# A change to a kernel

A Trainium2 kernel in raw Bass. Each change is traced through the code before it is run; then its result is given, and at the end why.

## The inputs

From the reference program:

~~~python
D_MODEL = 1024
BATCH = 1
SEQ = 512
DEPTH = 1
C_CONV = 512
CONV_WIDTH = 31
RW_HEADS = 8
RW_HEAD_DIM = 64
RW_WIDTH = RW_HEADS * RW_HEAD_DIM
LORA_W = 32
LORA_A = 32
LORA_G = 96
N_BRANCH = 2
PK_HEADS = 8
PK_DIM = 256
PK_HALF = PK_DIM // 2
N_KEYS = 128
N_EXPERTS = N_KEYS * N_KEYS
PK_TOPK = 16
EXPERT_BLOCK = 128
NORM_EPS = 1e-6
LN_EPS = 1e-5
GN_EPS = 64e-5
COL_CONV = 2 * C_CONV
COL_RKV = 3 * RW_WIDTH
COL_LORA = LORA_W + LORA_A + LORA_G
COL_GATE = N_BRANCH * D_MODEL
D_IN = COL_CONV + COL_RKV + COL_LORA + COL_GATE
kernel_name = 'hybrid_conv_rwkv7_peer_block'
_drawn_inputs = setup_inputs
def setup_inputs(seed: int = 0) -> dict:
    key = jax.random.key(seed)
    ks = jax.random.split(key, 40)
    f32 = jnp.float32
    L = DEPTH
    def nrm(k, shape, std):
        return jax.random.normal(k, shape, f32) * std
    def ones_noise(k, shape, base=1.0):
        return base + 0.05 * jax.random.normal(k, shape, f32)
    return {
        'x': jax.random.normal(ks[0], (BATCH, SEQ, D_MODEL), f32),
        'norm_mix_g': ones_noise(ks[1], (L, D_MODEL)),
        'w_in': nrm(ks[2], (L, D_MODEL, D_IN), D_MODEL ** -0.5),
        'conv_dw': nrm(ks[3], (L, CONV_WIDTH, C_CONV), CONV_WIDTH ** -0.5),
        'conv_dw_b': nrm(ks[4], (L, C_CONV), 0.02),
        'conv_ln_g': ones_noise(ks[5], (L, C_CONV)),
        'conv_ln_b': nrm(ks[6], (L, C_CONV), 0.02),
        'conv_pw': nrm(ks[7], (L, C_CONV, D_MODEL), C_CONV ** -0.5),
        'conv_pw_b': nrm(ks[8], (L, D_MODEL), 0.02),
        'rw_mu': jax.random.uniform(ks[9], (L, COL_RKV + COL_LORA), f32),
        'rw_w0': jax.random.uniform(ks[10], (L, RW_WIDTH), f32, -5.0, -1.0),
        'rw_w2': nrm(ks[11], (L, LORA_W, RW_WIDTH), 0.3 * LORA_W ** -0.5),
        'rw_a0': nrm(ks[12], (L, RW_WIDTH), 0.1),
        'rw_a2': nrm(ks[13], (L, LORA_A, RW_WIDTH), LORA_A ** -0.5),
        'rw_g2': nrm(ks[14], (L, LORA_G, RW_WIDTH), LORA_G ** -0.5),
        'rw_k_k': ones_noise(ks[15], (L, RW_WIDTH), 0.85),
        'rw_k_a': ones_noise(ks[16], (L, RW_WIDTH)),
        'rw_r_k': nrm(ks[17], (L, RW_HEADS, RW_HEAD_DIM), 0.1),
        'rw_gn_g': ones_noise(ks[18], (L, RW_WIDTH)),
        'rw_gn_b': nrm(ks[19], (L, RW_WIDTH), 0.02),
        'rw_w_o': nrm(ks[20], (L, RW_WIDTH, D_MODEL), RW_WIDTH ** -0.5),
        'w_out': nrm(ks[21], (L, D_MODEL, D_MODEL), D_MODEL ** -0.5),
        'norm_ffn_g': ones_noise(ks[22], (L, D_MODEL)),
        'peer_wq': nrm(ks[23], (L, D_MODEL, PK_HEADS * PK_DIM), D_MODEL ** -0.5),
        'peer_keys': nrm(ks[24], (L, PK_HEADS, 2, N_KEYS, PK_HALF), PK_HALF ** -0.5),
        'peer_u': nrm(ks[25], (L, N_EXPERTS, D_MODEL), D_MODEL ** -0.5),
        'peer_v': nrm(ks[26], (L, N_EXPERTS, D_MODEL), 0.25),
        'norm_f_g': ones_noise(ks[27], (D_MODEL,)),
    }
def setup_inputs(seed=0):
    import zlib
    import numpy as np
    out = dict(_drawn_inputs(seed))
    spreads = {}
    factors = {'conv_dw_b': 3.136,
     'conv_ln_b': 4.842,
     'conv_pw_b': 3.677,
     'rw_w2': 5.589,
     'rw_a0': 3.529,
     'rw_k_k': 12.095,
     'rw_gn_g': 3.119,
     'rw_gn_b': 15.329,
     'conv_ln_g': 3.101,
     'norm_ffn_g': 3.207}
    for name, (base, spread) in spreads.items():
        noise = np.random.default_rng([zlib.crc32(name.encode()), seed]).standard_normal(out[name].shape)
        drawn = base * np.exp(spread * noise) if base else spread * noise
        out[name] = __import__('jax').numpy.asarray(drawn.astype(out[name].dtype))
    for name, factor in factors.items():
        out[name] = (out[name] * factor).astype(out[name].dtype)
    return out
~~~

## The kernel

This version passes the check below. Parts that the changes do not touch are left out, as marked.

~~~python
from contextlib import ExitStack
import numpy as np
import concourse.bass as bass
from concourse import mybir
F32 = mybir.dt.float32
F32R = mybir.dt.float32r
U32 = mybir.dt.uint32
U16 = mybir.dt.uint16
ALU = mybir.AluOpType
ACT = mybir.ActivationFunctionType
AX = mybir.AxisListType
P = 128
D, T = 1024, 512
DC = D // P
# ... lines 15 to 17 left out
CHUNK = 64
TT = T // P
LW, LA, LG = 32, 32, 96
PKH, TOPK, NK = 8, 16, 128
NORM_EPS, LN_EPS, GN_EPS = 1e-6, 1e-5, 64e-5
C_ID, C_M1024, C_M512, C_HEAD1, C_CENTER, C_IOTA = range(6)
# ... lines 24 to 38 left out
KRV = "krv"
DECAY = float(np.exp(-0.5))
G = 4
PRE = 2
NG = NK // G
DT = TT - 1
TD = DT * P
# ... lines 46 to 61 stand in the diff
    sml = at("sml", 3, [P, NSMALL, HD])
    sel = at("sel", 5.5, [P, CB, HEADS])
# ... lines 64 to 138 left out
    h2H = at("h2H", 93, [P, DC, T], F32R)
    h2L = at("h2L", 109, [P, DC, T], F32R)
# ... lines 141 to 147 left out
    h2f = at("h2f", 173, [P, DC, T])
# ... lines 149 to 153 left out
    best = at("best", 181, [P, TT, PKH, TOPK])
# ... lines 155 to 159 left out
    ee = at("ee", 172, [P, TT, 2, P])
    gsum = at("gsum", 186, [P, TT, PKH])
    et = at("et", 76, [P, 3, TD])
    e2s = at("e2s", 186.75, [P, 2 * T_W])
    oh2 = at("oh2", 60, [P, 4, 4, P])
    rh = at("rh", 68, [P, 4, 4, P])
    wst = at("wst", 125, [P, 2, NK, T_W])
    uraw = at("uraw", 12, [P, G, DC, P])
    uH = at("uH", 28, [P, 2, DC, P], F32R)
    uL = at("uL", 36, [P, 2, DC, P], F32R)
# ... lines 170 to 184 stand in the diff
    spa = at("spa", 186.375, [P, SR])
    ssq = at("ssq", 186.5, [P, TT])
# ... lines 187 to 191 left out
    def C(i):
        return cst[:, i, :]
# ... lines 194 to 205 left out
        return a.rearrange("p (q c) n -> p q c n", q=2)
    def by_chunk(a, t):
# ... lines 208 to 215 stand in the diff
        flips = [frm(hd) ^ to(hd) for hd in range(HEADS)]
        out = {}
# ... lines 218 to 233 left out
    with ExitStack() as ctx:
        def sem(name):
            return ctx.enter_context(nc.semaphore(name))
        units = [ctx.enter_context(nc.psum_tensor(f"unit{i}", [P, 2, 512], F32)) for i in range(4)]
        bank = [units[i // 2][:, i % 2, :] for i in range(8)]
        filled = [sem(f"bank{i}_filled") for i in range(8)]
        taken = [sem(f"bank{i}_taken") for i in range(8)]
# ... lines 241 to 251 left out
        h_new, h_high, h_split = sem("h_new"), sem("h_high"), sem("h_split")
# ... lines 253 to 275 left out
        wst_stored = [sem(f"wst{i}_stored") for i in range(2)]
        u_loaded = [sem(f"u{i}_loaded") for i in range(G)]
        v_loaded = [sem(f"v{i}_loaded") for i in range(G)]
        wg_loaded = [sem(f"wg{i}_loaded") for i in range(2)]
        uh_ready, ul_ready, scores_done, gelu_ready = (sem(n) for n in [
            "uh_ready", "ul_ready", "scores_done", "gelu_ready"])
# ... lines 282 to 285 left out
        idx_ready, gf_loaded = sem("idx_ready"), sem("gf_loaded")
        row_loaded = [sem(f"row{k}_loaded") for k in range(SR)]
# ... lines 288 to 293 stand in the diff
            return [slice(0, 512), slice(512, D)] if t == DT - 1 else [slice(0, D)]
        def wait_low(eng, q, g):
            mine = [x for x in range(G) if (x in POOL_V) == (g in POOL_V)]
            eng.wait_ge(vl_pool if g in POOL_V else vl_dve, len(mine) * q + mine.index(g) + 1)
        def wait_filled(eng, name):
            eng.wait_ge(filled[turn[name][0]], turn[name][1])
        def wait_taken(eng, name):
            eng.wait_ge(taken[turn[name][0]], turn[name][2])
        def fill_sem(name):
            return filled[turn[name][0]]
        def take_sem(name):
            return taken[turn[name][0]]
        def ps(name):
            return bank[turn[name][0]]
# ... lines 308 to 310 left out
        def _(pe):
            def begin(name, b):
                if takes[b]:
                    pe.wait_ge(taken[b], takes[b])
                fills[b] += 1
                takes[b] += 1
                turn[name] = (b, fills[b], takes[b])
                return bank[b]
            ring = [0]
# ... lines 320 to 333 left out
            def mm(out, lhsT, rhs, start=True, stop=True):
                return pe.matmul(out, lhsT, rhs, start=start, stop=stop, skip_group_check=True)
# ... lines 336 to 352 left out
            def project(name, b, n, xH, xL, parts=None):
                o = begin(name, b)
                high_then_low(o, n, xH, xL, 0, 3 * DC, parts).then_inc(fill_sem(name), 1)
            def mean_square(name, b, total, nth):
                o = begin(name, b)
                pe.wait_ge(sum_grown, (nth + 1) * DC)
                mm(o[:, :], C(C_M1024), total[:, :]).then_inc(filled[b], 1)
            def piece(n, k0, k1):
                o = begin(f"w{n}", 6 + n % 2) if k0 == 0 else bank[6 + n % 2]
                last = high_then_low(o, n, hH, hL, k0, k1)
                if k1 == 3 * DC:
                    last.then_inc(fill_sem(f"w{n}"), 1)
# ... lines 365 to 381 left out
            last.then_inc(fill_sem("ms1"), 1)
# ... lines 383 to 391 left out
            for c in range(DC):
                pe.wait_ge(h_high, c + 1)
# ... lines 394 to 398 left out
            last_a.then_inc(fill_sem("lora_a"), 1)
            last_b.then_inc(fill_sem("lora_b"), 1)
# ... lines 401 to 407 left out
            def key_norms(n, k0, k1):
                u = begin_unit("knorm")
                pe.wait_ge(kk_squared, CB)
                def one(t, i):
                    last = mm(u[:, 0, t * HEADS:(t + 1) * HEADS], sqk[:, i, tile(t)], sel[:, i, :],
                              t == 0 and i == 0, t == TT - 1 and i == CB - 1)
                    if (t, i) == (TT - 1, CB - 1):
                        last.then_inc(fill_sem("knorm"), 1)
# ... lines 416 to 422 left out
            def low_rank(t):
# ... lines 424 to 428 left out
                last_w.then_inc(fill_sem(f"zw{t}"), 1)
# ... lines 430 to 734 left out
            for d in range(DC):
                n = W_P + d
                pe.wait_ge(wh_ready, n + 1)
                for name, b, c0, xH, xL, ready, per in ((f"pw{d}", 2 * (d % 2), 0, cyH, cyL, cy_ready, 1),
# ... lines 739 to 748 left out
                    last.then_inc(fill_sem(name), 1)
            for d in range(DC):
                project(f"wout{d}", 4 + d % 2, W_OUT + d, mixH, mixL, None if d else mix_ready)
            def key_scores(m):
# ... lines 753 to 757 left out
                last.then_inc(fill_sem(f"sc{m}"), 1)
# ... lines 759 to 765 left out
            o = begin("rt", 5)
            for t in range(TT):
                last = mm(o[:, t:t + 1], rs2[:, tile(t)], C(C_ID)[:, 0:1], t == 0, t == TT - 1)
# ... lines 769 to 774 stand in the diff
                last.then_inc(fill_sem(f"ht{k}"), 1)
            for k in range(2):
                o = begin(f"xs{k}", 3 * k)
                for c in range(DC // 2):
                    last = pe.transpose(o[:, c * P:(c + 1) * P], x1[:, 4 * k + c, TD:], C(C_ID))
                last.then_inc(fill_sem(f"xs{k}"), 1)
            def scores(n, s, quarter=None):
                for k in range(3 * DC) if quarter is None else range(6 * quarter, 6 * quarter + 6):
                    if k == 0:
                        pe.wait_ge(uh_ready, n + 1)
                        pe.wait_ge(gelu_ready, n + 1)
                    if k == 2 * DC:
                        pe.wait_ge(ul_ready, n + 1)
# ... lines 788 to 794 stand in the diff
                pe.wait_ge(taken[b], takes[b])
            pe.wait_ge(h_split, 2 * DC)
# ... lines 797 to 799 left out
            def across(name, b, src):
                o = begin(name, b)
                for t in range(DT):
                    last = pe.transpose(o[:, tile(t)], src(t), C(C_ID))
                last.then_inc(fill_sem(name), 1)
# ... lines 805 to 831 left out
            for t in range(DT):
                for c in range(DC):
                    last = pe.matmul(acc[t][:, c // 4, (c % 4) * P:(c % 4 + 1) * P], x1[:, c, tile(t)], C(C_ID),
                                     start=c % 4 == 0, stop=False, is_transpose=True, skip_group_check=True)
            last.then_inc(acc_begun, 1)
            pe.sem_inc(unit_done, G)
            def unit(q, g, final=False):
# ... lines 839 to 847 stand in the diff
                    last.then_inc(unit_done, 1)
            def group(q, more):
                for g in range(G):
                    unit(q, g, not more and g == G - 1)
                    if more and g % 2:
                        scores(NPRE + 2 * (q + 1) + g // 2, g // 2)
            scores(NPRE, 0)
# ... lines 855 to 861 left out
        def _(sp):
# ... lines 863 to 877 left out
            with sp.Fori(1, NW // WRAW) as i:
                for s in range(WRAW):
                    sp.wait_ge(wl_ready, WRAW * i + s - WRAW + 1)
                    sp.dma_start(wraw[:, s, :, :], wall[bass.ds(WRAW * i + s, 1)].rearrange(
                        "o p c n -> p (o c) n")).then_inc(w_loaded[s], 16)
            def load_u(row, slot):
                src = uT[row] if isinstance(row, int) else uT[bass.ds(row, 1)].rearrange("o p c n -> p (o c) n")
                sp.dma_start(uraw[:, slot, :, :], src).then_inc(u_loaded[slot], 16)
            def pre_row(i, j):
                return 2 * G * i + G * (j // 2) + j % 2
# ... lines 888 to 894 stand in the diff
            def store_g(n, s):
                sp.wait_ge(gelu_ready, n + 3)
                dst = g_dram[n] if isinstance(n, int) else g_dram[bass.ds(n, 1)].rearrange("n p t -> p (n t)")
                sp.dma_start(dst, ge[:, s, :]).then_inc(g_stored[s], 16)
# ... lines 899 to 904 left out
                    load_u(pre_row(i + 1, j), j)
                    store_g(4 * i + j, j % 2)
# ... lines 907 to 912 stand in the diff
                    sp.wait_ge(ul_ready, n + 1)
                    load_u(G * (j // 2) + PRE + j % 2 if last else pre_row(PRE_T // 4 + i + 1, j), j)
                    if last and j == 3:
                        first_wg()
# ... lines 917 to 931 stand in the diff
            with sp.Fori(0, WI - 1) as i:
                beside_w(i, False)
            beside_w(WI - 1, True)
            for i in range(2):
                sp.wait_ge(wst_stored[i], 16 * NTB // 2)
                sp.wait_ge(g_stored[i], 16 * NPRE // 2)
            load_wg(1, 1)
            def group_loads(q, par, more):
                if more:
                    for s in range(2):
                        sp.wait_ge(ul_ready, NPRE + 2 * q + s + 1)
                        load_u(G * (q + 2) + PRE + s, 2 * par + s)
                for g in range(G):
                    if g == G - 1 and more:
                        sp.wait_ge(act_ready, G * q + 2 * G)
# ... lines 947 to 953 left out
            sp.wait_ge(scores_done, NK)
# ... lines 955 to 961 left out
        def _(act):
            def fn(out, in_, f, **kw):
                return act.activation(out, in_, f, **kw)
# ... lines 965 to 972 left out
            def split_h(n):
# ... lines 974 to 978 left out
                fn(wH[:, n % WSPL, :, :], wraw[:, n % WRAW, :, :], ACT.Copy).then_inc(wh_ready, 1)
# ... lines 980 to 986 left out
            fn(wloH[:, :, :], wlo[:, :, :], ACT.Copy).then_inc(wloh_ready, 1)
            wait_filled(act, "ms1")
            act.wait_ge(s_first, 32)
            fn(root4[:, :], ps("ms1")[:, 0:TT], ACT.Sqrt, bias=vc("eps", 0)).then_inc(take_sem("ms1"), 1)
            split_h(0)
            split_h(1)
            for c in range(DC):
                act.wait_ge(h_new, c + 1)
                fn(hH[:, c, :], h[:, c, :], ACT.Copy).then_inc(h_high, 1)
            for name, dst, n, col in (("lora_a", lwa, LW + LA, 12), ("lora_b", lgs, LG, 13)):
                wait_filled(act, name)
                fn(dst[0:n, :], ps(name)[0:n, :], ACT.Copy, scale=omu[0:n, col:col + 1]).then_inc(lora_part, 1)
# ... lines 999 to 1028 left out
            for n in range(W_CONV):
                wait_filled(act, f"w{n}")
                dst = {"k": k_in, "r": r_in, "v": v_in}[KRV[n // CB]]
                fn(dst[:, n % CB, :], ps(f"w{n}")[:, :], ACT.Copy, scale=omu[:, n:n + 1]).then_inc(lerp_part, 1)
# ... lines 1033 to 1047 left out
            def after_fill(n):
                wait_filled(act, f"w{n}")
                if n >= W_GATE:
# ... lines 1051 to 1053 left out
                    fn(gst[:, k % 2, :], ps(f"w{n}")[:, :], ACT.Sigmoid).then_inc(take_sem(f"w{n}"), 1)
                elif n % 2 == 0:
                    if n > W_CONV:
                        wait_taken(act, f"w{n - 1}")
                    fn(sgb[:, :], ps(f"w{n}")[:, :], ACT.Sigmoid).then_inc(take_sem(f"w{n}"), 1)
                split_h(n + 2)
            def token_copies(t):
                s = t % 2
                for k, (name, dst) in enumerate((("nktT", nm[s][:, :, 0:HD]), ("vT", v_tok[s][:, :, :]),
                                                 ("beT", bm[s][:, :, 0:HD]), ("keT", ke_tok[s][:, :, :]))):
                    wait_filled(act, f"{name}{t}")
                    fn(heads(dst), pu(f"{name}{t}")[:, k % 2, :].rearrange("p (c q n) -> p q c n", q=2, n=HD),
                       ACT.Copy).then_inc(take_sem(f"{name}{t}"), 1)
# ... lines 1067 to 1081 left out
            def solved_copy(t):
                wait_filled(act, f"WS{t}")
                fn(ws[t % 2][:, :, :].rearrange("p a b -> p (a b)"), pu(f"WS{t}")[:, :, :].rearrange("p a b -> p (a b)"),
                   ACT.Copy).then_inc(take_sem(f"WS{t}"), 1)
            def input_copies(t):
                wait_filled(act, f"Y{t}")
                fn(bst[t % 2][:, :, :, :].rearrange("p a b c -> p a (b c)"), pu(f"B{t}")[:, :, 0:256],
                   ACT.Copy).then_inc(take_sem(f"B{t}"), 1)
                wait_taken(act, f"rk{t}")
                fn(by_chunk(yt, t), pu(f"Y{t}")[:, :, 256:].rearrange("p q (c n) -> p q c n", n=CHUNK),
                   ACT.Copy).then_inc(take_sem(f"Y{t}"), 1)
# ... lines 1093 to 1097 left out
            def centred(t):
# ... lines 1099 to 1103 left out
                fn(yt[:, :, tile(t)], src, ACT.Copy).then_inc(take_sem(f"gc{t}"), 1)
# ... lines 1105 to 1108 left out
            def o_split(t):
                wait_taken(act, f"gg{t}")
                fn(oH[:, :, tile(t)], yt[:, :, tile(t)], ACT.Copy).then_inc(o_high, 1)
# ... lines 1112 to 1193 left out
            for i in range(CB):
                act.wait_ge(cy_swish, i + 1)
                fn(cyH[:, i, :], cy[:, i, :], ACT.Copy).then_inc(cy_high, 1)
# ... lines 1197 to 1199 left out
            for d in range(DC):
# ... lines 1201 to 1203 left out
                fn(mixH[:, d, :], mm_[:, d % 2, :], ACT.Copy).then_inc(mix_high, 1)
            for d in range(DC):
# ... lines 1206 to 1208 left out
                fn(xgH[:, d, :], x1[:, d, :], ACT.Copy, scale=vc("gffn", d)).then_inc(xg_high, 1)
# ... lines 1210 to 1212 left out
            for m in range(2 * PKH):
# ... lines 1214 to 1216 left out
                fn(qt[:, m % 2, :], ps(f"q{m}")[:, :], ACT.Copy).then_inc(take_sem(f"q{m}"), 1)
                split_h(W_Q + m + 2)
                if m == 0:
                    wait_filled(act, "ms2")
# ... lines 1221 to 1233 stand in the diff
                    wait_filled(act, f"{name}{k}")
                    fn(dst[:, k * 512:(k + 1) * 512], ps(f"{name}{k}")[:, :], ACT.Copy).then_inc(
                        take_sem(f"{name}{k}"), 1)
            def u_high(n, lap, slot):
                act.wait_ge(u_loaded[slot], 16 * lap + 16)
                if not (isinstance(n, int) and n < 2):
                    act.wait_ge(scores_done, n - 1)
# ... lines 1241 to 1247 stand in the diff
            for j in range(2):
                ahead(0, 0, j)
# ... lines 1250 to 1261 left out
            def across_copy(j, name):
                wait_filled(act, name)
                fn(et[:, j, :], ps(name)[:, 0:TD], ACT.Copy).then_inc(take_sem(name), 1)
# ... lines 1265 to 1280 left out
            def w_batches(i, j):
                for b in range(4):
                    act.wait_ge(wmm_done, 4 + 16 * i + 4 * j + b + 1)
                    o = 4 * (4 * (j % 2) + b)
                    fn(wst[:, j // 2, :, o:o + 4].rearrange("p e t -> p t e"),
                       bank[6 + b % 2][:, :].rearrange("p (t e) -> p t e", t=4), ACT.Copy).then_inc(wst_ready, 1)
# ... lines 1287 to 1298 left out
            def a_high(q, g):
                act.wait_ge(act_ready, G * q + g + 1 + G)
                act.wait_ge(unit_done, G * q + g + 1)
                fn(aH[:, g, :], af[:, g % 2, :], ACT.Copy).then_inc(ah_ready, 1)
            def v_high(q, g):
                act.wait_ge(v_loaded[g], 16 * q + 16)
                act.wait_ge(unit_done, G * q + g + 1)
                fn(vH[:, g, :], vraw[:, g, :], ACT.Copy).then_inc(vh_ready, 1)
            def own_gelu(q, s):
                act.wait_ge(act_ready, G * q + s + 3)
                gelu(NPRE + 2 * q + s, s)
            def sparse_gelu(i):
                act.wait_ge(row_used, 2 * SR * i + SR)
                fn(spg[:, :], spd[:, :], ACT.Gelu).then_inc(sp_gelu, 1)
            for s in range(2):
                act.wait_ge(g_stored[s], 16 * NPRE // 2)
# ... lines 1315 to 1337 left out
            def square_sum(n, t, src):
                if n:
                    act.wait_ge(squared, n)
                fn(sqj[:, :], src, ACT.Square, accum_out=ssq[:, t:t + 1]).then_inc(squared, 1)
                act.wait_ge(squared, n + 1)
                fn(rsf[:, t:t + 1], ssq[:, t:t + 1], ACT.Sqrt, bias=vc("eps", 0), scale=1.0 / D).then_inc(rooted, 1)
            act.wait_ge(row_used, P * 2)
            square_sum(0, DT, accs[:, :])
            for t in range(DT):
                act.wait_ge(tile_done, t + 1)
                square_sum(t + 1, t, acc[t][:, :, :].rearrange("p a b -> p (a b)"))
        @block.vector
        def _(dve):
            count = [0]
            def tick(ins):
                count[0] += 1
                ins.then_inc(dve_order, 1)
                return count[0]
            def after(mark=None):
                dve.wait_ge(dve_order, mark or count[0])
            tt, tsc, stt = dve.tensor_tensor, dve.tensor_scalar, dve.scalar_tensor_tensor
# ... lines 1359 to 1368 left out
            def grow_sum(nth, total, sqt, c):
                dve.wait_ge(sq_ready, nth * DC + c + 1)
                if c:
                    dve.wait_ge(sum_grown, nth * DC + c)
                    tt(total[:, :], total[:, :], sqt[:, c % 2, :], ALU.add).then_inc(sum_grown, 1)
                else:
                    dve.tensor_copy(total[:, :], sqt[:, 0, :]).then_inc(sum_grown, 1)
            dve.wait_ge(sq_ready, 2)
            tt(rs[:, :], sq[:, 0, :], sq[:, 1, :], ALU.add).then_inc(sum_grown, 2)
            for c in range(2, DC):
                dve.wait_ge(sq_ready, c + 1)
                dve.wait_ge(sum_grown, c)
                tt(rs[:, :], rs[:, :], sq[:, c, :], ALU.add).then_inc(sum_grown, 1)
# ... lines 1382 to 1387 left out
            for c in range(DC + 1):
                if c < DC:
                    stt(h[:, c, :], xin[:, c, :], vc("gmix", c), bank[3][:, :], ALU.mult, ALU.mult).then_inc(h_new, 1)
                if c:
                    dve.wait_ge(h_high, c)
# ... lines 1393 to 1396 left out
            def lerp(name, dst, n, mu, part, nth, done):
                dve.wait_ge(part, nth)
                stt(dst[:, 1:], ps(name)[0:n, 0:T - 1], mu, dst[:, 1:], ALU.mult, ALU.add).then_inc(done, 1)
# ... lines 1400 to 1410 left out
            def key_unit(t):
                dve.wait_ge(affine_ready, t + 1)
                wait_filled(dve, f"knb{t}")
                stt(flat(kn[:, :, :]), flat(kn[:, :, :]), -1.0, pu(f"knb{t}")[:, 0, :], ALU.mult, ALU.mult).then_inc(
# ... lines 1415 to 1443 left out
            for n in range(W_CONV):
                dst = {"k": k_in, "r": r_in, "v": v_in}[KRV[n // CB]]
                lerp(f"w{n}", dst[:, n % CB, :], P, vc("mu", n), lerp_part, n + 1, take_sem(f"w{n}"))
# ... lines 1447 to 1477 left out
            def after_fill(n):
                if n < W_GATE and n % 2:
# ... lines 1480 to 1482 left out
                    tt(glu[:, i, TAPS - 1:], ps(f"w{n}")[:, :], sgb[:, :], ALU.mult).then_inc(take_sem(f"w{n}"), 1)
# ... lines 1484 to 1539 left out
            def state_added(t):
                wait_filled(dve, f"SR{t}")
                wait_taken(dve, f"Y{t}")
                if t:
                    dst, src = yt[:, :, tile(t)], pu(f"SR{t}")[:, 0, :].rearrange("p (c n) -> p c n", n=P)
                else:
                    dst = yt[:, :, CHUNK:P]
# ... lines 1547 to 1694 left out
            for d in range(DC):
# ... lines 1696 to 1699 left out
                stt(ma[:, :], ps(f"pw{d}")[:, :], vc("pwb", d), sga[:, d % 2, :], ALU.add, ALU.mult).then_inc(
                    take_sem(f"pw{d}"), 1)
                wait_filled(dve, f"wo{d}")
                tt(mb[:, :], ps(f"wo{d}")[:, :], sgw[:, d % 2, :], ALU.mult).then_inc(take_sem(f"wo{d}"), 1)
# ... lines 1704 to 1707 left out
                tt(mm_[:, d % 2, :], ma[:, :], mb[:, :], ALU.add).then_inc(mixed, 1)
                split_l(W_P + d + 2)
                mix_low(d)
            for d in range(DC):
                dve.wait_ge(xr_loaded, 16)
                wait_filled(dve, f"wout{d}")
                tt(x1[:, d, :], ps(f"wout{d}")[:, :], x1[:, d, :], ALU.add).then_inc(take_sem(f"wout{d}"), 1)
# ... lines 1715 to 1717 left out
                stt(xgL[:, d, :], x1[:, d, :], vc("gffn", d), xgH[:, d, :], ALU.mult, ALU.subtract).then_inc(xg_split, 1)
# ... lines 1719 to 1726 left out
            for m in range(2 * PKH):
                if m < DC:
                    stt(h2f[:, m, :], x1[:, m, :], vc("gffn", m), rs2[:, :], ALU.mult, ALU.mult).then_inc(h_new, 1)
# ... lines 1730 to 1750 left out
            rows = best[:, :, :, :].rearrange(hk)
            flat_sum = gsum[:, :, :].rearrange("p a b -> p (a b)")
            def gates_below_best():
                tick(dve.tensor_copy(gsum[:, :, :], best[:, :, :, 0]))
                after()
                tt(rows, rows, bc(flat_sum, TOPK), ALU.subtract).then_inc(best_sub, 1)
            def gates_divided():
                dve.wait_ge(best_exp, 1)
                tick(dve.tensor_reduce(flat_sum, rows, AX.X, ALU.add))
                after()
                tick(dve.reciprocal(flat_sum, flat_sum))
                after()
# ... lines 1763 to 1768 stand in the diff
                tick(tt(cand[:, :, :, :], bc2(tv[:, t, 0], TOPK), bc1(tv[:, t, 1], TOPK), ALU.add))
                after()
                for hd in range(PKH):
                    cd = cand[:, hd].rearrange("p a b -> p (a b)")
                    tick(dve.max(best[:, t, hd, 0:8], cd))
# ... lines 1774 to 1805 left out
                for j in range(2):
                    picked = tt(ee[:, t, j, :].rearrange("p (h k) -> p h k", h=PKH),
                                *[oneh[:, j, n].rearrange("p k h -> p h k") for n in range(2)], ALU.add)
                    if j == 0:
                        tick(picked)
# ... lines 1811 to 1817 stand in the diff
                    ul_ready, 1)
            wait_filled(dve, "e1T")
            dve.tensor_copy(et[:, 0, :], ps("e1T")[:, 0:TD]).then_inc(take_sem("e1T"), 1)
# ... lines 1821 to 1824 left out
            with dve.Fori(0, WI) as i:
                for j in range(4):
                    for b in range(4):
                        dve.wait_ge(wmm_done, 16 * i + 4 * j + b + 1)
                        for k in range(4):
# ... lines 1830 to 1832 left out
                            if k >= POOL_HOT:
                                ins = tsc(oh2[:, b, k, :], C(C_IOTA), et[:, 1, tok], None, ALU.is_equal)
                        ins.then_inc(rh_ready, 1)
                        if b == 2:
                            u_low(PRE_T + 4 * i + j + 1, (j + 1) % 4)
# ... lines 1838 to 1844 stand in the diff
                src = gl[:, par, g, :] if g < PRE else ge[:, g - PRE, :]
                tt(af[:, g % 2, :].rearrange("p (b t) -> p b t", t=T_W), src.rearrange("p (b t) -> p b t", t=T_W),
                   wg[:, par, :, g, :], ALU.mult).then_inc(act_ready, 1)
            def a_low(q, g):
                dve.wait_ge(ah_ready, G * q + g + 1)
                tt(aL[:, g, :], af[:, g % 2, :], aH[:, g, :], ALU.subtract).then_inc(al_ready, 1)
            def v_low(q, g):
                if g in POOL_V:
# ... lines 1853 to 1873 stand in the diff
            dve.sem_inc(al_ready, 2)
            u_low(NPRE + 1, 1)
            def step(i, par, more):
                q = 2 * i + par
                base = 2 * (1 - par)
                def row(k):
                    if par == 0:
                        dot(i, k)
                    else:
                        add_row(i, k)
# ... lines 1884 to 1893 left out
                if par:
                    gate(i)
                    row(0)
                    row(1)
                row(2)
# ... lines 1899 to 1916 stand in the diff
            step(NG // 2 - 1, 0, True)
            step(NG // 2 - 1, 1, False)
            dve.wait_ge(gf_loaded, 16)
            for n, t in enumerate((DT, *range(DT))):
# ... lines 1921 to 1924 left out
                for cols in parts(t):
                    stt(yo[:, t, cols], src[:, cols], rsf[:, t:t + 1], gfb[:, cols], ALU.mult, ALU.mult).then_inc(
                        y_ready, 1)
        @block.gpsimd
        def _(pool):
            def store_gate(n):
                k = n - W_GATE
                wait_taken(pool, f"w{n}")
                pool.dma_start(gate_dram[k], gst[:, k % 2, :]).then_inc(gate_stored[k % 2], 16)
            def load_gates(d):
# ... lines 1935 to 1940 left out
                pool.dma_start(sga[:, d % 2, :], gate_dram[2 * d]).then_inc(gate_loaded[d % 2], 16)
                pool.dma_start(sgw[:, d % 2, :], gate_dram[2 * d + 1]).then_inc(gate_loaded[d % 2], 16)
# ... lines 1943 to 1958 left out
            for m in range(2 * PKH - 2):
                n = W_Q + m + 2
                pool.wait_ge(wh_ready, n + 1)
                pool.wait_ge(wl_ready, n)
                pool.tensor_tensor(wL[:, n % WSPL, :, :], wraw[:, n % WRAW, :, :], wH[:, n % WSPL, :, :],
# ... lines 1964 to 1970 stand in the diff
                pool.tensor_tensor(uL[:, slot % 2, :, :], uraw[:, slot, :, :], uH[:, slot % 2, :, :],
                                   ALU.subtract).then_inc(ul_ready, 1)
            def fetch(n):
# ... lines 1974 to 1982 stand in the diff
                    u_low(4 * i + j, j)
            wait_taken(pool, "e2T")
            pool.wait_ge(idx_ready, 1)
            def hots(i):
                pool.tensor_copy(e2s[:, :], et[:, 1, bass.ds(2 * T_W * i, 2 * T_W)]).then_inc(pool_order, 1)
# ... lines 1988 to 2002 left out
                hots(i)
            def v_low(q, g):
# ... lines 2005 to 2010 stand in the diff
                pool.wait_ge(wst_stored[i], 16 * NTB // 2)
            for n in range(6, SR):
# ... lines 2013 to 2045 left out
def kernel(x, norm_mix_g, w_in, conv_dw, conv_dw_b, conv_ln_g, conv_ln_b, conv_pw, conv_pw_b,
# ... lines 2047 to 2079 left out
    arrays = {
# ... lines 2081 to 2087 left out
        "wall": np.concatenate(order, 0),
        "w2a2": np.concatenate([np.asarray(rw_w2)[0], np.asarray(rw_a2)[0]], 0),
        "g2": np.asarray(rw_g2)[0],
        "keysT": np.asarray(peer_keys)[0].reshape(2 * PKH, NK, P).transpose(2, 0, 1),
        "uT": np.asarray(peer_u)[0].reshape(NK, NK, DC, P).transpose(0, 3, 2, 1),
# ... lines 2093 to 2098 stand in the diff
    for name, a in arrays.items():
# ... lines 2100 to 2106 stand in the diff
    r = run_bass_kernel_spmd(nc, [arrays], core_ids=[0])
    return r.results[0]["y"].reshape(1, T, D)
~~~

## The check

Each version is built for the chip and then run in the instruction-level simulator with its race detector on. The run must end, and the outputs must be finite and agree with the reference within bounds. A version can fail by a data race, a semaphore race, a deadlock, NaN or inf, wrong values, a read of memory that it has not written, or a refusal by the build. The simulator fills memory that was never written with NaN and refuses most reads of bytes that still belong to an earlier tile.

## Change 1, to the kernel above

~~~diff
--- before.py
+++ after.py
@@ -46,16 +46,21 @@
 T_W = 32
 NTB = TD // T_W
 WI = TD // (2 * T_W)
+TN = 352
+NB = TN // T_W
+XN = TD - TN
+XS = P // XN
 NPRE = PRE * NG
 PRE_W = 4 * WI
 PRE_T = NPRE - PRE_W
-SR = 8
-RING = (169, 173, 191, 195, 199, 203, 149, 153)
+SM, SX = 8, 2
+SR = SM + SX
+RING = (169, 173, 191, 195, 199, 203, 149.5, 153.5, 141.5, 145.5)
 POOL_V = ()
 POOL_HOT = 2
 KB = 1024
 def build(nc, xT, consts, smalls, sels, reset, vecs, wlora, wall, w2a2, g2, keysT, uT, u_tab, v_tab, gfrow,
-          w_dram, g_dram, gate_dram, y):
+          folds, w_dram, g_dram, gate_dram, y):
     def at(name, kb, shape, dt=F32):
         return nc.alloc_sbuf_tensor_at(name, shape, dt, offset=16512 + int(kb * KB))
     cst = at("cst", 0, [P, NCONST, P])
@@ -170,15 +175,21 @@
     vraw = at("vraw", 44, [P, G, D])
     vH = at("vH", 60, [P, G, D], F32R)
     vL = at("vL", 76, [P, G, D], F32R)
-    ge = at("ge", 183, [P, 2, TD])
-    aH = at("aH", 125, [P, G, TD], F32R)
-    aL = at("aL", 131, [P, G, TD], F32R)
-    gl = at("gl", 137, [P, 2, PRE, TD])
-    af = at("af", 3, [P, 2, TD])
-    wg = at("wg", 157, [P, 2, NTB, G, T_W])
+    ge = at("ge", 183, [P, 2, TN])
+    aH = at("aH", 125, [P, G, TN], F32R)
+    aL = at("aL", 130.5, [P, G, TN], F32R)
+    gl = at("gl", 136, [P, 2, PRE, TN])
+    af = at("af", 3, [P, 2, TN])
+    wg = at("wg", 157.5, [P, 2, NB, G, T_W])
     h2T = at("h2T", 187, [P, D])
     accs = at("accs", 177, [P, D])
     idx = at("idx", 9, [P, P], U32)
+    idxt = at("idxt", 9.5, [P, P], U32)
+    idxx = at("idxx", 10, [P, XN], U32)
+    gtx = at("gtx", 10.125, [P, XN])
+    fold = at("fold", 10.25, [P, XN])
+    h2X = at("h2X", 93, [P, DC, T])[:, :, TD:]
+    accX = at("accX", 109, [P, DC, T])[:, :, TD:]
     ring = [at(f"ring{k}", o, [P, D]) for k, o in enumerate(RING)]
     spd = at("spd", 186.25, [P, SR])
     spg = at("spg", 186.3125, [P, SR])
@@ -208,8 +219,12 @@
         return a[:, :, t * P:(t + 1) * P].rearrange("p c (q n) -> p q c n", n=CHUNK)
     def half(q):
         return slice(HD * q, HD * q + HD)
+    def strip(q):
+        return slice(XN * q, XN * q + XN)
     def tile(t):
         return slice(t * P, (t + 1) * P)
+    def dense(t):
+        return slice(t * P, min((t + 1) * P, TN))
     def turned(lv, hd):
         return 0 if lv in (0, 5) else (hd >> (lv + 1) % 2) & 1
     def laid(frm, to):
@@ -288,6 +303,7 @@
         row_used, sp_gelu, sp_gated = sem("row_used"), sem("sp_gelu"), sem("sp_gated")
         squared, rooted, inverted = sem("squared"), sem("rooted"), sem("inverted")
         y_ready, y_stored = sem("y_ready"), sem("y_stored")
+        x_moved = sem("x_moved")
         block = ctx.enter_context(nc.Block())
         acc = [units[0], units[1], units[3]]
         def parts(t):
@@ -769,6 +785,12 @@
             last.then_inc(fill_sem("rt"), 1)
             pe.wait_ge(h_new, 2 * DC)
             for k in range(2):
+                o = begin(f"hx{k}", 5 - k)
+                for c in range(DC // 2):
+                    for q in range(XS):
+                        last = mm(o[strip(q), c * P:(c + 1) * P], h2f[:, 4 * k + c, TN:TD], C(C_ID))
+                last.then_inc(fill_sem(f"hx{k}"), 1)
+            for k in range(2):
                 o = begin(f"ht{k}", 6 + k)
                 for c in range(DC // 2):
                     last = pe.transpose(o[:, c * P:(c + 1) * P], h2f[:, 4 * k + c, TD:], C(C_ID))
@@ -788,7 +810,7 @@
                     c = k // 2 if k < 2 * DC else k - 2 * DC
                     u = uH if k < 2 * DC else uL
                     x = h2L if k < 2 * DC and k % 2 else h2H
-                    last = mm(bank[4 + s][:, 0:TD], u[:, s, c, :], x[:, c, 0:TD], k == 0, k == 3 * DC - 1)
+                    last = mm(bank[4 + s][:, 0:TN], u[:, s, c, :], x[:, c, 0:TN], k == 0, k == 3 * DC - 1)
                     if k == 3 * DC - 1:
                         last.then_inc(scores_done, 1)
             for b in (4, 5):
@@ -839,9 +861,15 @@
                 pe.wait_ge(al_ready, G * q + g + 3)
                 wait_low(pe, q, g)
                 for t in range(DT):
+                    toks = dense(t)
                     for l, r in ((aH, vH), (aH, vL), (aL, vH)):
                         for k in range(2):
-                            last = mm(acc[t][:, k, :], l[:, g, tile(t)], r[:, g, k * 512:(k + 1) * 512], False, final)
+                            last = mm(acc[t][0:toks.stop - toks.start, k, :], l[:, g, toks],
+                                      r[:, g, k * 512:(k + 1) * 512], False, final)
+                    if final and t == DT - 1:
+                        pe.wait_ge(row_used, P // SM * 2 * SR)
+                        for k in range(2):
+                            last = mm(acc[t][P - XN:, k, :], fold[:, :], accX[:, 4 * k:4 * k + 4, :], False, True)
                     if final:
                         last.then_inc(tile_done, 1)
                 if not final:
@@ -888,7 +916,7 @@
             def load_v(q, g):
                 sp.dma_start(vraw[:, g, :], v_tab[bass.ds((G * q + g) * P, P), :]).then_inc(v_loaded[g], 16)
             def load_wg(q, par):
-                sp.dma_start(wg[:, par], w_dram[:, :, bass.ds(q * G, G), :].rearrange("b p e t -> p b e t")
+                sp.dma_start(wg[:, par], w_dram[0:NB, :, bass.ds(q * G, G), :].rearrange("b p e t -> p b e t")
                              ).then_inc(wg_loaded[par], 16)
                 sp.dma_start(gl[:, par], g_dram[bass.ds(q * PRE, PRE)].rearrange("n p t -> p n t")
                              ).then_inc(wg_loaded[par], 16)
@@ -907,6 +935,13 @@
             sp.wait_ge(ee_ready, 1)
             for g in range(G):
                 load_v(0, g)
+            sp.wait_ge(idx_ready, 2)
+            rest = slice(P - XN, P)
+            gates = best[:, DT - 1].rearrange("p a b -> p (a b)")
+            for q in range(XS):
+                sp.dma_start(idxx[strip(q), :], idxt[rest, strip(q)]).then_inc(x_moved, 16)
+                sp.dma_start(gtx[strip(q), :], gates[rest, strip(q)]).then_inc(x_moved, 16)
+            sp.dma_start(fold[:, :], folds).then_inc(x_moved, 16)
             def beside_w(i, last):
                 for j in range(4):
                     n = PRE_T + 4 * i + j
@@ -917,15 +952,15 @@
                     if j % 2:
                         sp.wait_ge(wst_ready, 2 + 16 * i + 8 * (j // 2) + 8)
                         b = j // 2
-                        if last:
-                            sp.dma_start(wg[:, 0, NTB - 2 + b], wst[:, b, 0:G, :]).then_inc(wg_loaded[0], 16)
+                        if last and b == 0:
+                            sp.dma_start(wg[:, 0, NB - 1], wst[:, b, 0:G, :]).then_inc(wg_loaded[0], 16)
                         sp.dma_start(w_dram[bass.ds(2 * i + b, 1)].rearrange("b p e t -> p (b e) t"),
                                      wst[:, b, :, :]).then_inc(wst_stored[b], 16)
                     store_g(n, j % 2)
             def first_wg():
                 for i in range(2):
                     sp.wait_ge(wst_stored[i], 16 * (NTB // 2 - 1))
-                sp.dma_start(wg[:, 0, 0:NTB - 2], w_dram[0:NTB - 2, :, 0:G, :].rearrange("b p e t -> p b e t")
+                sp.dma_start(wg[:, 0, 0:NB - 1], w_dram[0:NB - 1, :, 0:G, :].rearrange("b p e t -> p b e t")
                              ).then_inc(wg_loaded[0], 16)
                 sp.wait_ge(wst_stored[0], 16 * NTB // 2)
                 sp.dma_start(gl[:, 0], g_dram[0:PRE].rearrange("n p t -> p n t")).then_inc(wg_loaded[0], 16)
@@ -1221,13 +1256,17 @@
                     root(rs2[:, :], "ms2", 0).then_inc(take_sem("ms2"), 1)
                 elif 2 <= m < DC + 2:
                     act.wait_ge(h_new, DC + m - 1)
-                    fn(h2H[:, m - 2, :], h2f[:, m - 2, :], ACT.Copy).then_inc(h_high, 1)
+                    fn(h2H[:, m - 2, 0:TN], h2f[:, m - 2, 0:TN], ACT.Copy).then_inc(h_high, 1)
                 if m == 2 * PKH - 2:
                     act.wait_ge(wl_ready, NW)
                     act.wait_ge(u_loaded[0], 16)
                     fn(uH[:, 0, :, :], uraw[:, 0, :, :], ACT.Copy).then_inc(uh_ready, 1)
             wait_filled(act, "rt")
             fn(rtok[:, :], ps("rt")[:, 0:TT], ACT.Copy).then_inc(take_sem("rt"), 1)
+            for k in range(2):
+                wait_filled(act, f"hx{k}")
+                fn(h2X[:, 4 * k:4 * k + 4, :], ps(f"hx{k}").rearrange("p (c n) -> p c n", n=P), ACT.Copy).then_inc(
+                    take_sem(f"hx{k}"), 1)
             wait_filled(act, "ht1")
             for name, dst in (("ht", h2T), ("xs", accs)):
                 for k in range(2):
@@ -1241,7 +1280,7 @@
                 fn(uH[:, slot % 2, :, :], uraw[:, slot, :, :], ACT.Copy).then_inc(uh_ready, 1)
             def gelu(n, s):
                 act.wait_ge(scores_done, n + 1)
-                fn(ge[:, s, :], bank[4 + s][:, 0:TD], ACT.Gelu).then_inc(gelu_ready, 1)
+                fn(ge[:, s, :], bank[4 + s][:, 0:TN], ACT.Gelu).then_inc(gelu_ready, 1)
             def ahead(n0, i, j):
                 u_high(n0 + 4 * i + j + 1, n0 // 4 + i + (j + 1) // 4, (j + 1) % 4)
             act.sem_inc(gelu_ready, 2)
@@ -1763,6 +1802,7 @@
                 tt(rows, rows, bc(flat_sum, TOPK), ALU.mult).then_inc(ee_ready, 1)
             after()
             dve.wait_ge(h_split, 2 * DC)
+            tick(dve.memset(accX[:, :, :], 0.0))
             wait_filled(dve, "ht1")
             tick(dve.tensor_copy(iow[:, :, :], bc(C(C_IOTA)[:, 0:TOPK], PKH)))
             for t in range(TT):
@@ -1811,7 +1851,8 @@
                 picked.then_inc(ee_picked, 1)
                 after()
                 dve.wait_ge(ee_picked, t + 1)
-            stt(idx[:, :], ee[:, DT, 0, :], float(NK), ee[:, DT, 1, :], ALU.mult, ALU.add).then_inc(idx_ready, 1)
+            for t, dst in ((DT, idx), (DT - 1, idxt)):
+                stt(dst[:, :], ee[:, t, 0, :], float(NK), ee[:, t, 1, :], ALU.mult, ALU.add).then_inc(idx_ready, 1)
             def u_low(n, slot):
                 dve.wait_ge(uh_ready, n + 1)
                 tt(uL[:, slot % 2, :, :], uraw[:, slot, :, :], uH[:, slot % 2, :, :], ALU.subtract).then_inc(
@@ -1838,7 +1879,7 @@
             def weigh(i, par, g):
                 q = 2 * i + par
                 if g == 0:
-                    dve.wait_ge(wg_loaded[par], 32 * i + (32 if par else 64))
+                    dve.wait_ge(wg_loaded[par], 32 * i + (32 if par else 48))
                 if g >= PRE:
                     dve.wait_ge(gelu_ready, NPRE + 2 * q + g - PRE + 3)
                 dve.wait_ge(al_ready, G * q + g + 1)
@@ -1853,21 +1894,27 @@
                     return
                 dve.wait_ge(vh_ready, G * q + g + 1)
                 tt(vL[:, g, :], vraw[:, g, :], vH[:, g, :], ALU.subtract).then_inc(vl_dve, 1)
+            def by_chunk_of_d(a):
+                return a[:, :].rearrange("p (c n) -> p c n", n=P)
             def dot(i, k):
                 dve.wait_ge(row_loaded[k], 32 * i + 16)
-                stt(ring[k][:, :], ring[k][:, :], 1.0, h2T[:, :], ALU.mult, ALU.mult,
-                    accum_out=spd[:, k:k + 1]).then_inc(row_used, 1)
+                row, x = (ring[k][:, :], h2T[:, :]) if k < SM else (by_chunk_of_d(ring[k]), h2X)
+                stt(row, row, 1.0, x, ALU.mult, ALU.mult, accum_out=spd[:, k:k + 1]).then_inc(row_used, 1)
             def gate(i):
                 dve.wait_ge(sp_gelu, i + 1)
-                tt(spa[:, :], spg[:, :], best[:, DT].rearrange("p a b -> p (a b)")[:, bass.ds(SR * i, SR)],
-                   ALU.mult).then_inc(sp_gated, 1)
+                tt(spa[:, 0:SM], spg[:, 0:SM], best[:, DT].rearrange("p a b -> p (a b)")[:, bass.ds(SM * i, SM)],
+                   ALU.mult)
+                tt(spa[:, SM:], spg[:, SM:], gtx[:, bass.ds(SX * i, SX)], ALU.mult).then_inc(sp_gated, 1)
             def add_row(i, k):
                 dve.wait_ge(row_loaded[k], 32 * i + 32)
                 if k == 0:
                     dve.wait_ge(sp_gated, i + 1)
                 dve.wait_ge(row_used, 2 * SR * i + SR + k)
-                stt(accs[:, :], ring[k][:, :], spa[:, k:k + 1], accs[:, :], ALU.mult, ALU.add).then_inc(row_used, 1)
+                row, total = (ring[k][:, :], accs[:, :]) if k < SM else (by_chunk_of_d(ring[k]), accX)
+                stt(total, row, spa[:, k:k + 1], total, ALU.mult, ALU.add).then_inc(row_used, 1)
             dve.wait_ge(ee_ready, 1)
+            dve.wait_ge(x_moved, 16 * (2 * XS + 1))
+            wait_taken(dve, "hx1")
             wait_taken(dve, "ht1")
             wait_taken(dve, "xs1")
             dve.sem_inc(act_ready, G)
@@ -1899,18 +1946,20 @@
                 weigh(i, par, 2)
                 row(3)
                 a_low(q, 2)
+                row(4)
                 if more:
                     u_low(NPRE + 2 * (q + 1), base)
-                row(4)
+                row(5)
                 v_low(q, 2)
-                row(5)
+                row(6)
                 weigh(i, par, 3)
-                row(6)
+                row(7)
                 a_low(q, 3)
                 if more:
                     u_low(NPRE + 2 * (q + 1) + 1, base + 1)
+                row(8)
                 v_low(q, 3)
-                row(7)
+                row(9)
             with dve.Fori(0, NG // 2 - 1) as i:
                 step(i, 0, True)
                 step(i, 1, True)
@@ -1964,7 +2013,7 @@
                                    ALU.subtract).then_inc(wl_ready, 1)
                 if 2 <= m < DC + 2:
                     pool.wait_ge(h_high, DC + m - 1)
-                    pool.tensor_tensor(h2L[:, m - 2, :], h2f[:, m - 2, :], h2H[:, m - 2, :],
+                    pool.tensor_tensor(h2L[:, m - 2, 0:TN], h2f[:, m - 2, 0:TN], h2H[:, m - 2, 0:TN],
                                        ALU.subtract).then_inc(h_split, 1)
             def u_low(n, slot):
                 pool.wait_ge(uh_ready, n + 1)
@@ -1974,9 +2023,10 @@
                 i, half, k = n // (2 * SR), n // SR % 2, n % SR
                 if n >= SR:
                     pool.wait_ge(row_used, n - SR + 1)
+                rows, m = (idx, SM * i + k) if k < SM else (idxx, SX * i + k - SM)
                 pool.indirect_dma_start(
                     out=ring[k][:, :], out_offset=None, in_=(u_tab, v_tab)[half],
-                    in_offset=bass.IndirectOffsetOnAxis(ap=idx[:, SR * i + k:SR * i + k + 1], axis=0)
+                    in_offset=bass.IndirectOffsetOnAxis(ap=rows[:, m:m + 1], axis=0)
                 ).then_inc(row_loaded[k], 16)
             with pool.Fori(0, PRE_T // 4) as i:
                 for j in range(4):
@@ -2005,6 +2055,7 @@
                 pool.wait_ge(vh_ready, G * q + g + 1)
                 pool.tensor_tensor(vL[:, g, :], vraw[:, g, :], vH[:, g, :], ALU.subtract).then_inc(vl_pool, 1)
             pool.wait_ge(acc_begun, 1)
+            pool.wait_ge(x_moved, 16 * (2 * XS + 1))
             for n in range(2, 6):
                 fetch(n)
             for i in range(2):
@@ -2093,6 +2144,7 @@
         "u_tab": np.asarray(peer_u)[0],
         "v_tab": np.asarray(peer_v)[0],
         "gfrow": np.broadcast_to(np.asarray(norm_f_g), (P, D)),
+        "folds": (np.arange(P)[:, None] % XN == np.arange(XN)[None, :]).astype(np.float32),
     }
     nc = bacc.Bacc("TRN2", target_bir_lowering=False, num_devices=1)
     args = {}
@@ -2100,7 +2152,7 @@
         arrays[name] = a = np.ascontiguousarray(a)
         args[name] = nc.dram_tensor(name, a.shape, mybir.dt.from_np(a.dtype), kind="ExternalInput").ap()
     args["w_dram"] = nc.dram_tensor("w_dram", (NTB, P, NK, T_W), F32, kind="Internal").ap()
-    args["g_dram"] = nc.dram_tensor("g_dram", (NPRE, P, TD), F32, kind="Internal").ap()
+    args["g_dram"] = nc.dram_tensor("g_dram", (NPRE, P, TN), F32, kind="Internal").ap()
     args["gate_dram"] = nc.dram_tensor("gate_dram", (2 * DC, P, T), F32, kind="Internal").ap()
     args["y"] = nc.dram_tensor("y", (TT, P, D), F32, kind="ExternalOutput").ap()
     build(nc, **args)
~~~

### Trace

1. The hunks in order.
 - Constants: TN = 352, NB = 11, XN = 32, XS = 4, SM = 8, SX = 2, SR = 10 with ten ring addresses; a new argument `folds`.
 - Addresses: `ge`, `aH`, `aL`, `gl`, `af`, `wg` narrow to TN or NB; new `idxt`, `idxx`, `gtx`, `fold`; `h2X` and `accX` lie on the tails of h2H and h2L.
 - Helpers `strip` and `dense`; semaphore `x_moved`.
 - PE: `hx0`/`hx1` in banks 5 and 4; scores to TN columns; units over `dense(t)`; a fold matmul waiting on `row_used`.
 - SP: wg loads of NB batches, nine small DMAs on `x_moved`, one first-batch store for b == 0 only.
 - ACT: h2H to TN, `h2X` copies, gelu to TN.
 - DVE: accX memset, `idxt`, the wg count 48, the dot/gate/add split, ten rows per step.
 - Pool: h2L to TN, `fetch` from idx or idxx, an `x_moved` wait.
 - Host: `folds`, smaller `g_dram`.

2. Do the new addresses fit together? aH is 4·352·4 = 5632 bytes, 125 to 130.5. aL ends at 136. gl is 5632 bytes, ending at 141.5. Rings 8 and 9 cover 141.5 to 149.5, rings 6 and 7 cover 149.5 to 157.5. wg is 2·11·4·32·4 = 11264 bytes, 157.5 to 168.5, below ring 0 at 169. spd, spg and spa are 40 bytes at 64-byte spacing. wst covers 125 to 157, so rings 6 to 9 lie on it; `for n in range(6, SR)` follows `pool.wait_ge(wst_stored[i], 16 * NTB // 2)`, which closes that. Other tenants of 9.5 to 10.375 are in left-out lines.

3. Is `hx` legal and ordered? Each output is `o[strip(q), ...]`, 32 partitions at 0, 32, 64 or 96, with lhsT [128, 32] and the identity as rhs. The PSUM page of the Trainium skill says a first matmul clears bits, not data, over the bank and its written quadrants; nothing accumulates here, so repeated starts do no harm. `begin` waits for the earlier takers of banks 5 and 4. ACT takes both before "ht1", and `for b in (4, 5): pe.wait_ge(taken[b], takes[b])` protects the scores. No cycle appears: ACT's rt copy, which frees bank 5, precedes its hx wait.

4. Who writes h2X, accX, idxx, gtx and fold before their readers? h2X comes from the two ACT copies, and DVE has `wait_taken(dve, "hx1")`. accX is memset after `h_split` 2·DC; h2L's writer now stops at column 352, so the tail is untouched. idxx and gtx come from partitions 96 to 127 of `idxt` and tile 2 of `best`, that is tokens 352 to 383. SP first waits `ee_ready` 1 and `idx_ready` 2. Nine DMAs give 144, and both waits ask 16·(2·4+1) = 144, the full count.

5. Does the wg count agree? At the last w batch i = 5, b = 0 writes batch 10 = NB − 1 (16), `first_wg` loads 0 to 9 (16), and gl adds 16: 48, as `(32 if par else 48)` says. Its `wst_stored` wait of 80 means five stores per parity, batches 0 to 9. Closed.

6. Is the fold placed rightly? `dense(2)` is 256 to 352, so units write partitions 0 to 95 of acc[2], and the fold writes 96 to 127 with start False onto transposed x1. An fp32 transpose sets the bits, so the sum adds. The rhs [128, 4, 128] is 512 columns, one bank.

7. Does `gate` lack an ordering? Its first `tt` has no increment; the second increments `sp_gated`, and `add_row` k = 0 waits for it. VectorE is strict FIFO, and an intervening DVE operation plus the semaphore stand between write and read. That closes for spa.

8. Now the `row_used` totals. DVE runs 16 pairs of steps, i = 0 to 15. An even step increments 10 times (dots), an odd step 10 times (adds). The first pair ends at 20, pair i = 7 at 160, the last at 320. `sparse_gelu` waits 2·SR·i + SR: 10, 150, 310. `add_row` waits 20i + 10 + k. `fetch` waits n − 9. The PE fold waits `P // SM * 2 * SR` = 16·20 = 320. All of these follow SR.

9. One wait does not. ACT still ends with `act.wait_ge(row_used, P * 2)` and then `square_sum(0, DT, accs[:, :])`. P·2 = 256 was the total for SR = 8 (16·16). No hunk touches that line. With SR = 10, the value 256 is reached at i = 12: 240 + 10 dots + 6 adds. Three more pairs of adds to `accs` follow. The question is whether other edges hold ACT back.

10. ACT's own stream holds it for most of that. Its last `a_high(31, 3)` waits `act_ready`, which `weigh(15, 1, 3)` raises. In the new `step`, the order around it is `row(6)`, `weigh(i, par, 3)`, `row(7)`, `a_low(q, 3)`, `row(8)`, `v_low`, `row(9)`. So row(6) precedes the increment ACT sees, but row(7), that is `add_row(15, 7)`, comes after it. It writes `accs`, since k = 7 < SM. Rows 8 and 9 write accX and matter only to PE's 320.

11. Could another ACT wait cover row(7)? `sparse_gelu(15)` needs 310, which the dots give. `v_high(31, 3)` waits `v_loaded` and an earlier unit's `unit_done`. Each `a_high` waits only `act_ready` and `unit_done` of unit 127's predecessors. `tile_done` comes after square_sum(0). The loop lines 1315 to 1337 are left out, but every printed helper they can call waits on something at or before the last weigh. So nothing printed orders the DVE write of `accs` before the ACT Square read.

12. Do the two meet in time? After weigh 3, DVE starts row(7), 1024 fp32 elements at 1×, above 1 µs. ACT does a 352-element copy in about half a microsecond, then reads the same 4 KiB. Even with one more vH copy between them, the read starts close to the write's end with no edge. If it slips through, the norm of tile DT omits one expert, a smaller consequence.

13. Remaining places: the `dot` operands in 3-D view and `h2X` with stride are equal in element count; `weigh` splits 352 as 11·32; g_dram is [., 128, 352] against `ge[:, s, :]` of 352. These raise nothing.

14. The weighing: the stale 256 against a total of 320 leaves ACT's read of `accs` unordered with `add_row(15, 7)` on DVE. It holds on every schedule as a missing edge, and is met at the kernel's end. Wrong values would be second. The forecast is a data race on `accs`.

Verdict before the run: it fails with a data race (chance of passing: 4 in 100).

### Result

The version failed with a data race.

~~~text
RaceCondition: Single-core race (core 0)
READ(accs_185) without proper synchronization with prior op WRITE(accs_185) which is DVE instruction #2416, but this READ is only synchronized with DVE instructions through #2415.
Prior Instruction I-10870 : DVE TensorScalarPtr wait:S[row_used]>=317 out=[dt.float32@accs_185_set:[[1024, 128], [1, 1024]]] in=[dt.float32@ring7_200_set:[[1024, 128], [1, 1024]], dt.float32@spa_205_set+7:[[10, 128], [1, 1]], dt.float32@accs_185_set:[[1024, 128], [1, 1024]]] op0=AluOpType.mult reverse0=False op1=AluOpType.add reverse1=False apply_transpose=False is_tensor_scalar_addr=False is_scalar_tensor_tensor=True is_tensor_tensor_scan=False negate_second_output=False  update:S[row_used]++1
Current Instruction I-7647 : ACT Activation wait:S[row_used]>=256 out=[dt.float32@sqj_211_set:[[1024, 128], [1, 1024]], dt.float32@ssq_206_set+3:[[4, 128], [1, 1]]] in=[dt.float32@accs_185_set:[[1024, 128], [1, 1024]], 0, 1, 0] func=ActivationFunctionType.Square  update:S[squared]++1
~~~

## Trying a fix

Steps 9 to 11 found this: ACT's `row_used>=256` is the untouched `P * 2`. The DVE write with `row_used>=317`, ring7 and spa+7 is `add_row(15, 7)`, #2416, beyond the guarantee through #2415. ACT needs the ten-row total, 320, which PE's fold already awaits.

~~~diff
--- before.py
+++ after.py
@@ -1381,5 +1381,5 @@
                 act.wait_ge(squared, n + 1)
                 fn(rsf[:, t:t + 1], ssq[:, t:t + 1], ACT.Sqrt, bias=vc("eps", 0), scale=1.0 / D).then_inc(rooted, 1)
-            act.wait_ge(row_used, P * 2)
+            act.wait_ge(row_used, P // SM * 2 * SR)
             square_sum(0, DT, accs[:, :])
             for t in range(DT):
~~~

The wait becomes 320, past the 318 that `add_row(15, 7)` brings. No deadlock appears: rows 8 and 9 need fetches, counts, `a_low` and `v_low`, whose ACT copies come earlier in ACT's stream. The remaining risk is a hidden fault in the tail: `sqj`, `yo` and `gfb` have left-out addresses, left-out SP waits may hold old totals, and the fold's values were not yet compared. A pass is clearly more likely. Chance of passing: 81 in 100.

The patched version passed the check.

The pass confirms that a wait for 320 orders the Square after every add to `accs`, and that the tail hid no further fault the check finds; the patched version was not run on a chip. The patch cures the fault. 318 would cover `add_row(15, 7)`, the last write of `accs`; the wait for 320 also orders the Square after `row(8)` and `row(9)`, which write only `accX`. That ACT's last `v_high` comes earlier rests on left-out calls.

## Why change 1 failed

The deciding rule comes from the Trainium skill's architecture page: engines run in parallel and synchronise only through semaphores, and unsynchronised access to the same memory is a real hazard. With SR = 8, 16 pairs of 16 increments made `P * 2` the exact final total, which protected `square_sum(0, DT, accs[:, :])`. A chip would be exposed too; how often the read would come early there is not run.

The trace in hindsight. Steps 9 and 10 decided it: the total that no longer matched, and `row(7)` standing after `weigh(i, par, 3)`. Step 11 rested on left-out ACT lines ("The loop lines 1315 to 1337 are left out"); the message, which shows the read ordered only up to the instruction before that add, settles the doubt. Step 12's timing was not measured. The pass of the patched version shows no objection by the check to what steps 2 to 8 closed; the left-out tenants of 9.5 to 10.375 in step 2 were never shown.

To carry over. When a change alters how many increments a semaphore gets, here by adding rows, recompute the counts and compare every wait on that semaphore, above all those such as `P * 2` that do not follow the changed constants and that the diff leaves alone.
